# A change to a kernel

A Trainium2 kernel in Tile. Each change is traced through the code before it is run; then its result is given, and at the end why.

## The inputs

From the reference program:

~~~python
D_MODEL = 1024
BATCH = 1
SEQ = 512
DEPTH = 2
GRID_W = 64
CTX_LEN = 256
N_EVEN = (DEPTH + 1) // 2
N_ODD = DEPTH // 2
EPS = 1e-6
FOURIER_GROUPS = 4
FOURIER_GROUP_DIM = 128
FOURIER_WIDTH = FOURIER_GROUPS * FOURIER_GROUP_DIM
CONV_GROUPS = 4
CONV_WIDTH = 512
CONV_K = 3
EVEN_IN = FOURIER_WIDTH + 3 * CONV_WIDTH
EVEN_OUT = FOURIER_WIDTH + CONV_WIDTH
N_HEADS = 16
N_KV_HEADS = 4
GQA_GROUP = N_HEADS // N_KV_HEADS
HEAD_DIM = 64
Q_DIM = N_HEADS * HEAD_DIM
KV_DIM = N_KV_HEADS * HEAD_DIM
QKV_OUT = Q_DIM + 2 * KV_DIM
WINDOW = 128
ATT_BLOCK = 128
ROPE_BASE = 10000.0
ROPE_PAIRS_PER_AXIS = HEAD_DIM // 4
NEG_INF = -1e30
N_GROUPS = 4
EXPERTS_PER_GROUP = 8
N_EXPERTS = N_GROUPS * EXPERTS_PER_GROUP
TOP_K = 2
D_FF_EXPERT = 512
MOE_BLOCK = 128
kernel_name = "hybrid_fourier_conv_swa_hmoe_dit"
_drawn_inputs = setup_inputs
def setup_inputs(seed: int = 0) -> dict:
    key = jax.random.key(seed)
    ks = jax.random.split(key, 24)
    D = D_MODEL
    def nrm(k, shape, s):
        return jax.random.normal(k, shape, jnp.float32) * s
    return {
        "x": nrm(ks[0], (BATCH, SEQ, D), 1.0),
        "c": nrm(ks[1], (BATCH, D), 1.0),
        "ctx": nrm(ks[2], (BATCH, CTX_LEN, D), 1.0),
        "c_ctx": nrm(ks[3], (D,), 1.0),
        "w_mod": nrm(ks[4], (DEPTH, D, 6 * D), 0.5 * D ** -0.5),
        "b_mod": nrm(ks[5], (DEPTH, 6 * D), 0.01),
        "norm_mix_g": 1.0 + nrm(ks[6], (DEPTH, D), 0.02),
        "norm_ffn_g": 1.0 + nrm(ks[7], (DEPTH, D), 0.02),
        "w_in_even": nrm(ks[8], (N_EVEN, D, EVEN_IN), D ** -0.5),
        "conv_w": nrm(ks[9], (N_EVEN, CONV_K, CONV_WIDTH), CONV_K ** -0.5),
        "w_out_even": nrm(ks[10], (N_EVEN, EVEN_OUT, D), EVEN_OUT ** -0.5),
        "w_qkv": nrm(ks[11], (N_ODD, D, QKV_OUT), D ** -0.5),
        "q_norm_g": 1.0 + nrm(ks[12], (N_ODD, HEAD_DIM), 0.02),
        "k_norm_g": 1.0 + nrm(ks[13], (N_ODD, HEAD_DIM), 0.02),
        "sink_logit": nrm(ks[14], (N_ODD, N_HEADS), 1.0),
        "w_o": nrm(ks[15], (N_ODD, Q_DIM, D), Q_DIM ** -0.5),
        "w_router_g": nrm(ks[16], (DEPTH, D, N_GROUPS), D ** -0.5),
        "b_router_g": nrm(ks[17], (DEPTH, N_GROUPS), 0.01),
        "w_router_e": nrm(ks[18], (DEPTH, D, N_EXPERTS), D ** -0.5),
        "b_router_e": nrm(ks[19], (DEPTH, N_EXPERTS), 0.01),
        "w1": nrm(ks[20], (DEPTH, N_EXPERTS, D, D_FF_EXPERT), D ** -0.5),
        "w3": nrm(ks[21], (DEPTH, N_EXPERTS, D, D_FF_EXPERT), D ** -0.5),
        "w2": nrm(ks[22], (DEPTH, N_EXPERTS, D_FF_EXPERT, D), D_FF_EXPERT ** -0.5),
    }
def setup_inputs(seed=0):
    import zlib
    import numpy as np
    out = dict(_drawn_inputs(seed))
    spreads = {}
    factors = {'ctx': 2.875,
     'b_mod': 2.83,
     'norm_mix_g': 3.422,
     'norm_ffn_g': 3.579,
     'q_norm_g': 23.656,
     'k_norm_g': 22.098,
     'sink_logit': 8.0,
     'b_router_g': 31.098,
     'b_router_e': 7.757}
    for name, (base, spread) in spreads.items():
        noise = np.random.default_rng([zlib.crc32(name.encode()), seed]).standard_normal(out[name].shape)
        drawn = base * np.exp(spread * noise) if base else spread * noise
        out[name] = __import__('jax').numpy.asarray(drawn.astype(out[name].dtype))
    for name, factor in factors.items():
        out[name] = (out[name] * factor).astype(out[name].dtype)
    return out
~~~

## The kernel

This version passes the check below. Parts that the changes do not touch are left out, as marked.

~~~python
import math
from contextlib import contextmanager
import numpy as np
import concourse.bass as bass
import concourse.tile as tile
from concourse import mybir
from concourse.bass import ds
F32 = mybir.dt.float32
F32R = mybir.dt.float32r
BF = mybir.dt.bfloat16
I32 = mybir.dt.int32
AF = mybir.ActivationFunctionType
# ... lines 13 to 16 left out
D = 1024
# ... lines 18 to 33 left out
def host_constants():
    c = np.zeros((128, NCST), np.float32)
    def put(n, v):
        a, b = CST[n]
        c[:, a:b] = v
    p = np.arange(128)
    put("ident", np.eye(128))
    put("iota", p[None, :])
    put("pcol", p[:, None])
    put("gw", np.arange(4, 0, -1)[None, :])
    put("ew", np.arange(8, 0, -1)[None, :])
    put("blk", (np.arange(6) + 1)[None, :])
    def dft(n, scale):
        a = 2 * np.pi * (np.outer(np.arange(n), np.arange(n)) % n) / n
        return np.cos(a) * scale, np.sin(a) * scale
    def radix(n, r, scale):
        k = np.arange(128)[:, None, None] * (r * np.arange(128)[None, None, :] + np.arange(r)[None, :, None]) % n
        t = 2 * np.pi * k / n
        return np.ascontiguousarray(np.stack([np.cos(t) * scale, -np.sin(t) * scale], 2).reshape(128, -1)).astype(np.float32)
# ... lines 53 to 70 left out
def body(tc, I, out, upto=None, dbg=None):
    nc = tc.nc
    V, S, G, T, Y = nc.vector, nc.scalar, nc.gpsimd, nc.tensor, nc.sync
    def pool(name, bufs=1, side="left", space=None):
        kw = dict(name=name, bufs=bufs, reuse_waits="tile")
        if space is None:
            kw["side"] = side
        else:
            kw["space"] = space
        g = tc.tile_pool(**kw)
        p = g.__enter__()
        p_close[id(p)] = g
        return p
    p_close = {}
    @contextmanager
    def in_order(*engines, chain=None):
        bb = nc.cur_bb.bb
        n0 = len(bb.instructions)
        yield
        prev = {} if chain is None else chain
        for i in bb.instructions[n0:]:
            if i.engine in engines:
                if i.engine in prev:
                    tc.add_manual_dep(i, prev[i.engine], mybir.DependencyInfo(mybir.DependencyClass.NoSync, mybir.DependencyReason.DATA), reason="order")
                prev[i.engine] = i.name
    def close(*ps):
        for p in ps:
            p_close.pop(id(p)).__exit__(None, None, None)
# ... lines 99 to 101 left out
    small = pool("small", 2)
# ... lines 103 to 119 left out
    epst = stat.tile([128, 1], F32, name="epst")
    V.memset(epst, EPS)
    rsq = stat.tile([128, 2, 4], F32, name="rsq")
    def slot(i, shape, dt=F32):
        return R0.tile(shape, dt, name=f"w{i}")
    def rstd_steps(ss, n, div, bias=None, out=None):
        v = small.tile([128, n], F32, name=f"rv{n}")
        V.tensor_scalar(v, ss, 1.0 / div, EPS if bias is None else bias, op0=ALU.mult, op1=ALU.add)
        s = small.tile([128, n], F32, name=f"rs{n}")
        S.activation(s, ss, AF.Sqrt, bias=epst if bias is None else bias, scale=1.0 / div)
        yield
        r = small.tile([128, n], F32, name=f"rr{n}")
        V.reciprocal(r, s)
        t = small.tile([128, n], F32, name=f"rt{n}")
        V.scalar_tensor_tensor(t, r, -0.5, r, op0=ALU.mult, op1=ALU.mult)
        V.tensor_mul(t, t, v)
        r2 = small.tile([128, n], F32, name=f"rq{n}") if out is None else out
# ... lines 137 to 140 left out
    def rows_and_logits(m, xm, hq, a2, b2, ws, crow, route, h2dst, wk, psum):
# ... lines 142 to 144 left out
        ss = small.tile([128, 1], F32, name="ss")
        if last:
            s0 = small.tile([128, 1], F32, name="s0")
            r0 = small.tile([128, 1], F32, name="rb")
            S.activation(h2[:, 0:512], xm[:, 0:512], AF.Square, accum_out=s0)
            V.tensor_scalar(r0, s0, 1.0 / D, EPS, op0=ALU.mult, op1=ALU.add)
            if not parts:
                G.tensor_mul(h2[:, 0:512], xm[:, 0:512], a2[:, 0:512])
            yield
        hT = wk.tile([128, 8, 128], F32, name="hT")
        for hf in range(2):
# ... lines 156 to 158 left out
            S.copy(hT[:, hf * 4:hf * 4 + 4, :], p)
# ... lines 160 to 164 left out
        else:
            S.activation(h2, xm, AF.Square, accum_out=ss)
            if not parts:
                G.tensor_mul(h2, xm, a2)
            r = rstd_of(ss, 1, D)
        if parts:
            hi, lo = h2dst[m]
            S.activation(hi, xm, AF.Copy, scale=r)
# ... lines 173 to 176 left out
            else:
                route.lower.append(rest)
        else:
            V.scalar_tensor_tensor(h2, h2, r, b2, op0=ALU.mult, op1=ALU.add)
            route.wrote = (S if last else G).dma_start(h2dst[m * 128:(m + 1) * 128, :], h2)
# ... lines 182 to 189 left out
        def f(shape, dt=F32):
            n = math.prod(shape[1:])
            w = n if dt in (F32, I32) else (n + 1) // 2
            r = next(r for r in room if r[1] + w <= r[0].shape[1])
            v = r[0][0:shape[0], r[1]:r[1] + w]
            r[1] += w
            if dt != F32:
                v = v.bitcast(dt)[:, 0:n]
            if len(shape) > 2:
                ax = "abcd"[:len(shape) - 1]
                v = v.rearrange(f"p ({' '.join(ax)}) -> p {' '.join(ax)}", **dict(zip(ax[1:], shape[2:])))
            return v
# ... lines 202 to 206 left out
    class Route:
        def __init__(self, NT, tb, t, psum, acc, spill, quads=0):
# ... lines 209 to 212 left out
            self.lower = []
# ... lines 214 to 322 left out
        def rest(self, psum):
# ... lines 324 to 443 left out
            tot = t([128, 1])
            V.tensor_reduce(tot, lim, axis=AX.X, op=ALU.add)
            V.tensor_copy(tb["tot"], tot)
# ... lines 447 to 490 left out
    def overflow(layer, NT, tb, wt, w7, w8, mps, near, n_it):
        with tc.If(n_it > 0):
# ... lines 493 to 499 left out
            with tc.For_i(0, n_it, 1) as it:
# ... lines 501 to 524 left out
                else:
# ... lines 526 to 536 left out
                    G.indirect_dma_start(out=xo, out_offset=None, in_=h2_d, in_offset=bass.IndirectOffsetOnAxis(ap=gi[:, 0:1], axis=0),
# ... lines 538 to 569 left out
                for m in range(NT):
# ... lines 571 to 576 left out
                    for hf in range(2):
# ... lines 578 to 581 left out
                        V.tensor_add(near["x1"][m][:, hs], near["x1"][m][:, hs], tmp)
# ... lines 583 to 588 left out
    def tc_value(ap, lo, hi):
        return nc.values_load(ap, min_val=lo, max_val=hi, skip_runtime_bounds_check_because="bounded by the shapes")
    def moe(layer, NT, tb, ring, mp, mps, near):
# ... lines 592 to 605 left out
        after = dict(zip(order, order[1:]))
# ... lines 607 to 613 left out
        for i in range(len(at), 3 * NE):
            at.append(at[i - nslot])
        def fill(n=nslot):
            if near["spill"] or not loaded[0]:
                load(n)
            else:
                with in_order(mybir.EngineType.SP, chain=loads):
                    load(n)
        def load(n):
            while queue:
# ... lines 624 to 634 left out
                for ab in pair:
                    name, t = names[j][ab], ring[at[i + ab % 2]]
                    if wn == "w2" and j == last:
                        w = src[wn][layer, name].rearrange("o (p k) f -> (o p) k f", p=128)
                        v = t.rearrange("p (k f) -> p k f", k=4)
                        for h, a, b in ((0, 0, 4), (1, 0, 2), (1, 2, 4)) if NT == 4 else ((0, 0, 4), (1, 0, 4)):
                            hs = slice(h * 512, h * 512 + 512)
                            todo.append((h * 4 + a, v[:, a:b, hs], w[:, a:b, hs]))
                    else:
                        w = src[wn][layer, name].rearrange("o (p k) f -> (o p) (k f)", p=128)
                        for a, b in ((0, 4), (4, 6), (6, 8)) if wn == "w3" and j == last and NT == 4 else ((0, 4), (4, 8)):
                            todo.append((a, t[:, a * 512:b * 512], w[:, a * 512:b * 512]))
# ... lines 647 to 649 left out
                for _, t, w in todo:
                    issued.append(Y.dma_start(t, w).ins)
                    if j == last or 12 < len(issued) <= 24:
                        tc.add_manual_dep(issued[-1], issued[-2].name,
                                          mybir.DependencyInfo(mybir.DependencyClass.NoSync, mybir.DependencyReason.DATA), reason="order")
                    if len(issued) in near["held"]:
                        tc.add_manual_dep(issued[-1], near["held"][len(issued)].ins.name,
                                          mybir.DependencyInfo(mybir.DependencyClass.Sync, mybir.DependencyReason.DATA), reason="pace")
                    if 2 < len(issued) <= (14 if near["spill"] else 8):
                        tc.add_manual_dep(issued[-1], issued[-3].name,
                                          mybir.DependencyInfo(mybir.DependencyClass.Sync, mybir.DependencyReason.DATA), reason="pace")
        X, OT, Yr = {}, {}, {}
        def gather(j):
            return G.indirect_dma_start(out=near["xg"], out_offset=None, in_=h2_d,
# ... lines 664 to 669 left out
        def tokens_slots(j):
# ... lines 671 to 674 left out
            S.copy(oh, p)
            return oh
        def take(oh, hf):
            if near["h2"]:
# ... lines 679 to 684 left out
                S.copy(near["xr"][:, hf * 512:hf * 512 + 512], p)
            return near["xr" if near["h2"] else "xg"].rearrange("t (p k) -> t k p", k=8)
        def turn(j, xr, hf):
# ... lines 688 to 693 left out
            else:
                S.copy(X[j][:, hf * 4:hf * 4 + 4, :], p)
        def modulate(out, p, k):
            return S.activation(out, p, AF.Identity, bias=near["md"][:, 0, k:k + 1], scale=near["md"][:, 1, k:k + 1])
        def rows(j, hf, py_, between=lambda: None):
            ys = py_[hf]
            hs = slice(hf * 512, hf * 512 + 512)
            if split(j):
                yc = mp.tile([128, 512], F32, name="sg", bufs=2)
                V.scalar_tensor_tensor(yc, py_[0], near["gsc"][:, j + hf:j + hf + 1], near["grow"][1][:, hs], op0=ALU.mult, op1=ALU.mult)
                ys = py_[1 - hf]
                V.scalar_tensor_tensor(ys, py_[0], tb["gs"][:, j + hf:j + hf + 1], near["grow"][0][:, hs], op0=ALU.mult, op1=ALU.mult)
                V.tensor_add(ys, ys, yc)
            elif NT > 4:
                yc = mp.tile([128, 512], F32, name="sg", bufs=2)
                V.scalar_tensor_tensor(yc, ys, near["gsc"][:, j:j + 1], near["grow"][1][:, hs], op0=ALU.mult, op1=ALU.mult)
                V.scalar_tensor_tensor(ys, ys, tb["gs"][:, j:j + 1], near["grow"][0][:, hs], op0=ALU.mult, op1=ALU.mult)
                V.tensor_add(ys, ys, yc)
            elif j == last:
                Yr[j, hf] = [mp.tile([128, 512], F32, name="sg", bufs=2)]
                V.scalar_tensor_tensor(Yr[j, hf][0], ys, tb["gs"][:, j:j + 1], near["grow"][0][:, hs], op0=ALU.mult, op1=ALU.mult)
                return between()
            else:
                V.scalar_tensor_tensor(ys, ys, tb["gs"][:, j:j + 1], near["grow"][0][:, hs], op0=ALU.mult, op1=ALU.mult)
            Yr[j, hf] = [mp.tile([128, 512], F32R, name=f"y{hf}{i}", bufs=2 if both else 1) for i in range(2)]
            hi = S.copy(Yr[j, hf][0], ys)
            between()
            V.tensor_sub(Yr[j, hf][1], ys, Yr[j, hf][0].bitcast(F32))
            return hi
        def add(js, hf, m):
            xs = near["x1"][m][:, hf * 512:hf * 512 + 512]
            p = mps.tile([128, 512], F32, name="cp", bufs=2)
            js = js if isinstance(js, tuple) else (js,)
            for n, j in enumerate(js):
                for i, y in enumerate(Yr[j, hf]):
                    ot = OT[j][:, m * 128:(m + 1) * 128]
                    T.matmul(p, ot if len(Yr[j, hf]) > 1 else ot.bitcast(F32), y, start=n == 0 and i == 0, stop=n == len(js) - 1 and y is Yr[j, hf][-1])
            return V.tensor_add(xs, xs, p)
        both = NT > 4
        n_it = []
        PE = mybir.EngineType.PE
        chain = {}
# ... lines 736 to 744 left out
        def beyond():
            free = [ring[i] for i in at[3 * NE - nslot:3 * NE - 2]]
            overflow(layer, NT, tb, free[:4], *free[4:], mps, near, n_it[0] if n_it else tc_value(tb["tot"][0:1, 0:1], 0, 12))
            chain.clear()
# ... lines 749 to 752 left out
        def step(n):
            js = steps[n]
            j, end = js[0], n + 1 == len(steps)
            nj = None if end else steps[n + 1][0]
            ne = len(members(j))
            sl = 128 // ne
            H, P1, HT = {}, {}, {}
            banks = ("yp", "p") if any(len(x) > 1 for x in steps[:n]) else ("p", "yp")
            todo = [] if end and near["late"] else due(end)
            if near["late"]:
# ... lines 763 to 769 stand in the diff
                        issued.append(d.ins)
            def adds(k):
                for _ in range(min(k, len(todo))):
                    add(*todo.pop(0))
            with in_order(PE, chain=chain):
                for i, wn in enumerate(("w1", "w3")):
                    for b in js:
                        if b != j and i == 0:
                            X[b] = mp.tile([128, 8, 128], F32, name="xt", bufs=2 if both else 1)
# ... lines 779 to 794 left out
                        if i == 0:
                            H[b] = mp.tile([128, 512], F32, name="sg", bufs=2)[:, cs]
                            si = S.activation(H[b], ps[:, cs], AF.Silu)
# ... lines 798 to 805 left out
            if end and near["late"]:
                return last_step(j, H[j], P1[j], banks)
            for b in js:
                hm = V.tensor_mul(H[b], H[b], P1[b])
            if near["late"] and n == len(steps) - 2:
                near["late"].gains(hm.ins)
            with in_order(PE, chain=chain):
                def middle(b):
                    nk = 2 if split(b) else 4
                    hv = H[b].rearrange("t (p k) -> t k p", k=nk)
# ... lines 816 to 819 left out
                    S.copy(HT[b][:, 0:nk], p[:, 0:nk])
# ... lines 821 to 848 left out
                for b in js:
# ... lines 850 to 854 left out
                    for c, (hf, q) in enumerate([] if split(b) else [(h, k) for h in range(2) for k in range(4)] if end
# ... lines 856 to 860 left out
                        if end and not near["late"]:
                            if c == 3:
                                rows(j, 0, py_)
# ... lines 864 to 870 left out
                    if not end:
                        for hf in range(2):
                            rows(b, hf, py_)
                            left[hf].append(b)
# ... lines 875 to 879 left out
        def last_step(j, H, P1, banks):
            L_, D_ = near["late"], mybir.EngineType
            f = near["xg"]
            acc, hv = {}, H.rearrange("t (p k) -> t k p", k=4)
            def part(m, hf, js, place=None, stop=False):
                if place:
                    acc[m, hf] = mps.tile([128, 512], F32, name=place, bufs=2 if place == "cp" else 1)
                ys = [(x, y) for x in js for y in Yr[x, hf]]
                for c, (x, y) in enumerate(ys):
                    T.matmul(acc[m, hf], OT[x][:, m * 128:(m + 1) * 128], y, start=bool(place) and c == 0, stop=stop and c == len(ys) - 1)
            def put(m, hf):
                xs = near["x1"][m][:, hf * 512:hf * 512 + 512]
                near["done"] = V.tensor_add(xs, xs, acc[m, hf])
            def whole(m, hf):
                part(m, hf, left[hf] + [j], "cp", True)
                put(m, hf)
# ... lines 896 to 900 left out
            def scaled_rows(hf):
                V.tensor_mul(py_[hf], py_[hf], f[:, hf * 512:hf * 512 + 512])
                S.copy(Yr[j, hf][0], py_[hf])
            def lower(hf):
                V.tensor_sub(Yr[j, hf][1], py_[hf], Yr[j, hf][0].bitcast(F32))
            with in_order(D_.DVE, D_.Activation, chain=chain):
                V.tensor_scalar(f, near["grow"][0], tb["gs"][:, j:j + 1], None, op0=ALU.mult)
                V.scalar_tensor_tensor(f, near["grow"][1], near["gsc"][:, j:j + 1], f, op0=ALU.mult, op1=ALU.add)
# ... lines 909 to 921 stand in the diff
                for q in range(4):
                    T.transpose(p[:, q, :], hv[:, q, :], ident)
                HT = mp.tile([128, 4, 128], F32, name="ht", bufs=2)
                S.copy(HT, p)
# ... lines 926 to 971 stand in the diff
                near["held"].update({i: gather(0) for i in (13,)})
            one_hot(0)
            if near["h2"]:
                for f in near["lower"]:
                    lo = f()
                    tc.add_manual_dep(lo.ins, near["mark"].ins.name,
                                      mybir.DependencyInfo(mybir.DependencyClass.NoSync, mybir.DependencyReason.DATA), reason="order")
                    near["mark"] = lo
            with in_order(mybir.EngineType.PE, chain=near["chain"]):
# ... lines 981 to 991 left out
            with tc.issue_after(near["mark"].ins):
# ... lines 993 to 996 left out
            with in_order(mybir.EngineType.PE, mybir.EngineType.DVE):
                if not near["late"]:
                    rows(last, 1, py_, lambda: [near["done"](m, 0, add(last, 0, m)) for m in range(2, NT)])
# ... lines 1000 to 1004 left out
    fdp = pool("fdp")
    sil = fdp.tile([128, 8, 32], F32, name="sil")
    G.memset(sil, 0.0)
    craw = fdp.tile([128, 2, 8], F32, name="craw")
# ... lines 1009 to 1011 left out
    bm = fdp.tile([128, 512], F32, name="bm")
    G.memset(bm, 0.0)
    class ModFeed:
        def __init__(self, groups, psum_tile, whole=True):
            self.whole = whole
# ... lines 1017 to 1020 left out
        def load(self, i):
            if self.ld < len(self.todo):
# ... lines 1023 to 1025 left out
                for h in ((0, 1), (1, 2)) if self.whole and self.ld == 3 else ((0, 2),):
                    r = (Y if self.ld < 4 or not self.whole else G).dma_start(w[:, h[0]:h[1]], src[:, h[0]:h[1]])
                self.wt[self.ld] = (w, i)
                self.ld += 1
                return r.ins
        def step(self, again=-1):
# ... lines 1032 to 1036 left out
            if q == 0:
                bsrc = I["b_mod"][l, g * 2048:(g + 1) * 2048].rearrange("(q n) -> q n", q=4)
                for s in range(2):
                    G.dma_start(bm[s:128:32, :], bsrc)
            first, last = (q == 0, q == 3) if self.whole else (True, True)
# ... lines 1042 to 1048 left out
            if again is not None:
# ... lines 1050 to 1052 left out
            if q == 3:
                for s in range(2):
                    G.dma_start(mod_d[l, s, g * 2048:(g + 1) * 2048].rearrange("(q n) -> q n", q=4), bm[s:128:32, :])
    class SumFeed:
# ... lines 1057 to 1067 left out
        def tile(self):
            self.at += 1
            return self.rooms[self.at % len(self.rooms)].tile([128, D], F32, name="mw", bufs=2)
        def load(self):
            if self.ld < len(self.todo):
                v, k = self.todo[self.ld]
                self.ld += 1
                self.w.append(self.tile())
                G.dma_start(self.w[-1], I["w_mod"][self.layer].rearrange("(p k) n -> p k n", k=8)[:, k, v * D:(v + 1) * D])
# ... lines 1077 to 1090 left out
        def finish(self, v):
            ps, b = psB([128, 512]), self.tile()
            rows = b[0:64:32, 0:512]
            G.dma_start(rows, I["b_mod"][self.layer, v * D:(v + 1) * D].rearrange("(q n) -> q n", q=2))
# ... lines 1095 to 1098 left out
            G.dma_start(mod_d[self.layer, 0, v * D:(v + 1) * D].rearrange("(q n) -> q n", q=2), rows)
    xsrc = [I["x"][0, m * 128:(m + 1) * 128, :] for m in range(4)] + [I["ctx"][0, m * 128:(m + 1) * 128, :] for m in range(2)]
    pp = pool("ps0", space=PSUM)
    def psA(shape):
        return pp.tile(shape, F32, name="A", bufs=2)
# ... lines 1104 to 1113 left out
    def load_x():
        if len(xts) < 6:
            xts.append(st.tile([128, D], F32, name="xt", bufs=4))
            queue.append(Y.dma_start(xts[-1], xsrc[len(xts) - 1]).ins)
# ... lines 1118 to 1121 left out
    for i in range(2):
        queue.append(feed.load(i))
# ... lines 1124 to 1129 left out
    for m in range(6):
        xt = xts[m]
        ss = small.tile([128, 1], F32, name="ss")
        S.activation(psA([128, D]), xt, AF.Square, accum_out=ss)
# ... lines 1134 to 1137 left out
        for hf in range(2):
# ... lines 1139 to 1141 left out
            if hf:
                S.copy(dst[:, hf * 4:hf * 4 + 4, c0:c0 + 128], p)
# ... lines 1144 to 1147 left out
        if m == 1:
            load_x()
            load_x()
            for i in range(2, 4):
                queue.append(feed.load(i))
            for a, b in zip(queue, queue[1:]):
                tc.add_manual_dep(b, a.name, mybir.DependencyInfo(mybir.DependencyClass.NoSync, mybir.DependencyReason.DATA), reason="order")
    for i in range(2):
        feed.step(None)
    wraw = slot(0, [128, 8, 512])
    for c0, c1 in ((0, 128), (128, 512)):
        Y.dma_start(wraw[:, :, c0:c1], wv[:, :, c0:c1])
# ... lines 1160 to 1164 left out
    p = psA([64, 8, 128])
# ... lines 1166 to 1175 left out
    def split_pre(g):
        w = wraw[:, :, g * 128:(g + 1) * 128]
        S.copy(wpre[:, g, 0], w)
        (V if g else G).tensor_sub(wpre[:, g, 1], w, wpre[:, g, 0].bitcast(F32))
    for s, xn in ((0, xnl), (1, xnc)):
        if s == 0:
            split_pre(0)
        for k in range(8):
            E = G if s or k > 4 else V
            if s == 0 and k > 4:
                V.tensor_scalar(hhi[s][:, k, :], xn[:, k, :], A1[:, s, k:k + 1], AB[:, s, 0, k:k + 1], op0=ALU.mult, op1=ALU.add)
            else:
                mm["hi", s, k] = S.activation(hhi[s][:, k, :], xn[:, k, :], AF.Identity, bias=AB[:, s, 0, k:k + 1], scale=A1[:, s, k:k + 1])
            E.tensor_scalar(xn[:, k, :], xn[:, k, :], A1[:, s, k:k + 1], AB[:, s, 0, k:k + 1], op0=ALU.mult, op1=ALU.add)
            E.tensor_sub(hlo[s][:, k, :], xn[:, k, :], hhi[s][:, k, :].bitcast(F32))
    close(st)
    ym = [R1a.tile([128, 2, 8, 256], F32R, name=f"r{i}") for i in range(2)]
    def put_y(g, pieces):
        if len(ym) == 2:
            ym.append(R1a.tile([128, 2, 8, 256], F32R, name="r2"))
        for i, v in enumerate(pieces):
            S.copy(ym[i][:, 0, g, :], v)
# ... lines 1198 to 1217 left out
    def proj_pre():
        ps = [psA([128, L + LC]) for _ in range(2)]
        for s in range(2):
            for g in range(2):
                if s == 0 and g == 1:
                    with tc.issue_after(mm["hi", 0, 4].ins):
# ... lines 1224 to 1228 left out
            if s == 0:
                with tc.issue_after(mm["last"].ins):
                    feed.step()
        return ps
    def proj(wr):
        ps = psA([128, L + LC])
        for kh in range(2):
            w = wr(kh * 4)
            whi = tp.tile([128, 4, 128], F32R, name="whi", bufs=3)
            S.copy(whi, w)
# ... lines 1239 to 1246 left out
    def four_a(g):
        ps = pre[g] if g < 2 else proj(lambda k0: wraw[:, k0:k0 + 4, g * 128:(g + 1) * 128])
        aT = tp.tile([128, L + LC + 4], F32, name="t3", bufs=2)
        S.copy(aT[:, 0:L + LC], ps)
        return aT
    def four_b(g, aT):
        U = fp.tile([128, 6, 256], F32, name="U")
        for mm in range(3):
# ... lines 1255 to 1258 left out
            S.copy(U[:, 2 * mm:2 * mm + 2, :], p)
# ... lines 1260 to 1275 left out
        ps = psA([128, L + LC])
# ... lines 1277 to 1286 left out
    for g in range(4):
        aT = four_a(g)
        if g:
            with tc.issue_after(mm["last"].ins):
                feed.step()
        if g == 0:
            with tc.issue_after(mm["last"].ins):
                sums = SumFeed(1, (2, 3, 4, 5), sp)
        if prev is not None:
# ... lines 1296 to 1304 left out
    def router_loads(layer, t, E, places):
# ... lines 1306 to 1313 left out
        for s_, place in enumerate(places):
            md.append(place.rearrange("p (a k) -> p a k", a=2))
# ... lines 1316 to 1319 left out
    for j in range(4):
        wr4 = wconv[j]
        pc = proj(lambda k0: wr4[:, k0:k0 + 4, 1, :])
        if prev is not None:
            four_b(3, prev)
            prev = None
            close(fp)
# ... lines 1327 to 1332 left out
        S.copy(csb[:, 0:L + LC], pc)
# ... lines 1334 to 1336 left out
        if j == 2:
            wout = load_wout(0, 3)
            whl0 = [slot(2, [128, 8, 512], F32R)]
            for k in range(8):
                S.copy(whl0[0][:, k, :], wout[:, k, :])
            rw0 = fdp.tile([128, 512], F32, name="bm")
            rw0 = router_loads(0, rw0, G, [rw0[:, 336:352], rw0[:, 352:368]])
# ... lines 1344 to 1347 left out
        S.activation(z[:, 1:1 + N2], u[:, 1:1 + N2], AF.Copy, scale=cw[:, 1, j:j + 1])
# ... lines 1349 to 1353 left out
        if j == 3:
            whl0.append(slot(1, [128, 8, 512], F32R))
# ... lines 1356 to 1362 left out
    close(cp, tp, sp, hp)
    def mixer_out(layer, NT, lhs, raws, whls, x1, psA, psB, hq, rq, mk_route, h2dst, mdp, rw=None):
        if rw is None:
# ... lines 1366 to 1383 left out
        for hf in range(2):
            wraw, whl = raws(hf), whls[hf]
            for j in range(8 if wraw is not None else 0):
                S.copy(whl[0][:, j, :], wraw[:, j, :])
                V.tensor_sub(whl[1][:, j, :], wraw[:, j, :], whl[0][:, j, :].bitcast(F32))
            rl = {}
            def tile(m):
                nonlocal gr, a2, b2, gfr, route
                s = 0 if m < 4 else 1
                if m in (0, 4):
                    gr = row(rq, "gr", mod_d[layer, s, 2 * D + hf * 512:2 * D + hf * 512 + 512], Y if hf or layer else G, bufs=2)
                    if hf and NT > 4:
                        E = G if m else Y
                        if m:
                            a2 = gfr
                        else:
                            a2 = row(hq, "a2", mod_d[layer, s, 4 * D:5 * D], E)
                            gfr = row(rq, "gfr", I["norm_ffn_g"][layer])
                            V.scalar_tensor_tensor(a2, a2, 1.0, gfr, op0=ALU.add, op1=ALU.mult)
                            t = row(hq, "h2", mod_d[layer, 1, 4 * D:5 * D], bufs=3)
                            V.scalar_tensor_tensor(gfr, t, 1.0, gfr, op0=ALU.add, op1=ALU.mult)
                        b2 = row(hq, "b2", mod_d[layer, s, 3 * D:4 * D], E)
                    if not hf:
                        router(s)
                if hf:
                    if m == 0:
                        route = mk_route()
                    rl[m] = rows_and_logits(m, x1[m], hq, a2, b2, ws[s], crow[s], route, h2dst, rq, psB)
                    if m == NT - 1:
                        next(rl[m])
                ps = psA([128, 512])
                for j in range(8):
                    if j == 4:
                        yield
                    for i, (a, b) in enumerate(((0, 0), (1, 0), (0, 1))):
                        T.matmul(ps, lhs(m, a, j), whl[b][:, j, :], start=j == 0 and i == 0, stop=j == 7 and i == 2)
                if layer == 0 and hf == 0 and m < 2:
                    feed.step()
                hs = slice(hf * 512, hf * 512 + 512)
                V.tensor_mul(ps, ps, gr)
                V.tensor_add(x1[m][:, hs], x1[m][:, hs], ps)
                yield
# ... lines 1426 to 1430 left out
            PE, DVE = mybir.EngineType.PE, mybir.EngineType.DVE
            chain = {}
            going = []
            for m in range(NT):
                with in_order(*((PE, DVE) if m else (PE,)), chain=chain):
# ... lines 1436 to 1440 left out
                    going = [g for g in going if next(g, 0) is None]
                    if m > 0:
                        next(rl[m - 1])
                    for a, b in zip(cuts, cuts[1:]):
                        if b == m:
                            going.append(route.tiles(a, b))
                            next(going[-1])
            with in_order(PE, DVE, chain=chain):
                next(rl[m])
                going = [g for g in going if next(g, 0) is None]
                next(rl[m])
                going.append(route.tiles(cuts[-2], NT))
# ... lines 1453 to 1455 left out
        route.md, route.chain = mds[0], chain
# ... lines 1457 to 1459 left out
    tb = {"gate": lst.tile([128, 2, 6], F32, name="gate"), "pos": lst.tile([128, 12], F32, name="pos"),
          "tok": lst.tile([128, 17], F32, name="tok"), "gs": lst.tile([128, 18], F32, name="gs"),
          "gi": lst.tile([128, 17], I32, name="gi"), "even": lst.tile([1, 16], I32, name="even"), "odd": lst.tile([1, 16], I32, name="odd"),
          "tot": lst.tile([128, 1], I32, name="tot")}
    x1p = pool("x1p", side="right")
    x1 = [x1p.tile([128, D], F32, name=f"x{m}") for m in range(6)]
# ... lines 1466 to 1468 left out
    for m in range(6):
        Y.dma_start(x1[m], xsrc[m])
    rt0 = []
    def mk_route0():
        rt0.append(slot(0, [128, 4096]))
        return Route(6, tb, carve(rt0[0]), psB, lambda sh: pp.tile(sh, F32, name="M", bufs=1), 1)
    route = mixer_out(0, 6, lambda m, a, j: ym[m // 2][:, a, j, (m % 2) * 128:(m % 2) * 128 + 128],
                      lambda hf: load_wout(1, 0) if hf else None, [whl0, [R1b.tile([128, 8, 512], F32R, name=f"r{i}") for i in (3, 4)]],
                      x1, psA, psB, hq, rq, mk_route0, h2_d, rq, rw0)
    close(rq, hq, pp)
# ... lines 1479 to 1494 left out
    def shifted(mp, tb, n, m):
        r = [tb["tok"]]
        for i in range(1, n):
            r.append(mp.tile([128, 17], F32, name=f"tok{i}"))
# ... lines 1499 to 1507 left out
    def split_to(wraw, whi, wlo, E, ks=range(8)):
        for k in ks:
            S.copy(whi[:, k, :], wraw[:, k, :])
            E.tensor_sub(wlo[:, k, :], wraw[:, k, :], whi[:, k, :].bitcast(F32))
        return [(whi[:, k, :], wlo[:, k, :]) for k in range(8)]
    wkv = []
    wraw = r0.rearrange("p (k n) -> p k n", k=8)
    class Late:
# ... lines 1516 to 1519 left out
        def gains(self, ins):
            bb = nc.cur_bb.bb
            n0 = len(bb.instructions)
            gains()
            tc.add_manual_dep(bb.instructions[n0], ins.name, mybir.DependencyInfo(mybir.DependencyClass.NoSync, mybir.DependencyReason.DATA), reason="order")
        def weights(self):
            return [Y.dma_start(wraw[:, h * 4:h * 4 + 4], qkv[:, h * 4:h * 4 + 4, 1024:1536]) for h in range(2)]
        def cast(self, a, b):
            if not a:
                wkv.append((slot(1, [128, 8, 512], F32R), slot(2, [128, 8, 512], F32R)))
# ... lines 1530 to 1539 stand in the diff
            V.tensor_scalar(rsq[:, m, 2:3], rsq[:, m, 0:1], 1.0 / D, EPS, op0=ALU.mult, op1=ALU.add)
# ... lines 1541 to 1547 stand in the diff
    hfs = []
    scaled = []
    def modulated(m, xn, hf_, psum):
        s = 0 if m < 4 else 1
        xv = xn.rearrange("t (p k) -> t k p", k=8)
        for hf in range(2):
            p = psum([128, 4, 128])
            for q in range(4):
                T.transpose(p[:, q, :], xv[:, hf * 4 + q, :], ident)
            for q in range(4):
                k = hf * 4 + q
                if hf:
                    scaled.append(S.activation(hf_[:, k, :], p[:, q, :], AF.Identity, bias=AB[:, s, 0, k:k + 1], scale=A1[:, s, k:k + 1]))
                else:
                    V.tensor_scalar(hf_[:, k, :], p[:, q, :], A1[:, s, k:k + 1], AB[:, s, 0, k:k + 1], op0=ALU.mult, op1=ALU.add)
    near = {"chain": route.chain, "quads": 0, "late": Late(), "h2": None, "spill": 1, "x1": x1, "xg": mx_[:, 0, :], "grow": [mx_[:, 1, :], mx_[:, 2, :]],
            "iota": slots_iota(mp)}
    G.memset(near["xg"], 0.0)
# ... lines 1566 to 1588 left out
        for i in range(1, 3):
            V.tensor_scalar(near["tok"][i][:, FIXED:17], tb["tok"][:, FIXED:17], -256.0 * i, None, op0=ALU.add)
    run(rest0)
    close(mps, R1b, R1a, mp)
    pp = pool("ps1", space=PSUM)
    kvp = pool("kvp")
    ap_ = pool("att")
    ro = pool("ro")
    rot = ro.tile([128, 2, 4, 2, 64], F32, name="rot")
# ... lines 1598 to 1603 stand in the diff
        w = slot(i, [128, 8, 512])
        Y.dma_start(w, qkv[:, :, c0:c0 + 512])
        return w
    def split_w(wraw):
        lo, hi = [[wp.tile([128, 640], F32R, name="P", bufs=16)[:, 0:512] for _ in range(8)] for _ in range(2)]
        for k in range(8):
            S.copy(hi[k], wraw[:, k, :])
        for k in range(8):
            V.tensor_sub(lo[k], wraw[:, k, :], hi[k].bitcast(F32))
        return list(zip(hi, lo))
# ... lines 1614 to 1620 stand in the diff
        return pp.tile(shape, F32, name="B", bufs=3)
    def qk_norm_rope(ps, nh, a, m, wk, rope, dst):
        n = nh * 64
        sq = wk.tile([128, n], F32, name="sq")
        S.activation(sq, ps, AF.Square)
        ss = small.tile([128, nh], F32, name=f"ss{nh}")
        V.tensor_reduce(ss, sq.rearrange("p (h d) -> p h d", d=64), axis=AX.X, op=ALU.add)
        r = rstd_of(ss, nh, 64)
        o = wk.tile([128, n], F32, name="qo")
        ov = o.rearrange("p (h d) -> p h d", d=64)
        pv = ps.rearrange("p (h d) -> p h d", d=64)
        if rope:
# ... lines 1633 to 1639 left out
            G.tensor_add(o, o, t)
# ... lines 1641 to 1643 left out
        S.copy(dst[:, :, 0].bitcast(F32R), dst[:, :, 1])
        (G if nh == 8 and m < 2 else V).tensor_sub(dst[:, :, 1], dst[:, :, 1], dst[:, :, 0])
    def toks(m):
        return (0, slice(m * 128, (m + 1) * 128)) if m < 4 else (1, slice((m - 4) * 128, (m - 3) * 128))
    def proj_qkv(m, whl, order):
        ps = psA([128, 512])
        st, ms = toks(m)
        for i, (h, b) in enumerate(order((hhi, 0), (hlo, 0), (hhi, 1))):
            for k in range(8):
                T.matmul(ps, h[st][:, k, ms], whl[k][b], start=k == 0 and i == 0, stop=k == 7 and i == 2)
        return ps
    def st_norm(m):
        if m < 2:
            hf_ = hfs[m]
        else:
            xn = cb.tile([128, D], F32, name="xn", bufs=2)
            ss = small.tile([128, 1], F32, name="ss")
            S.activation(xn, x1[m], AF.Square, accum_out=ss)
            S.activation(xn, x1[m], AF.Copy, scale=rstd_of(ss, 1, D))
            hf_ = cb.tile([128, 8, 128], F32, name="hf")
            modulated(m, xn, hf_, psB)
        st, ms = toks(m)
        hi = S.copy(hhi[st][:, :, ms], hf_)
        if m == 0:
            tc.add_manual_dep(scaled[4].ins, hi.ins.name, mybir.DependencyInfo(mybir.DependencyClass.NoSync, mybir.DependencyReason.DATA), reason="order")
        (G if m else V).tensor_sub(hlo[st][:, :, ms], hf_, hhi[st][:, :, ms].bitcast(F32))
# ... lines 1670 to 1676 stand in the diff
            qk_norm_rope(ps[:, 0:256], 4, 1, m, wk, m < 4, kk)
            kro[m] = kk
        if m < 5:
            after(cb)
        else:
            late_kv.append(after)
    def st_kt(m):
        ms = slice(m * 128, (m + 1) * 128)
        for part in range(2):
            p = psB([64, 4, 128])
            for g in range(4):
                T.transpose(p[:, g, :], kro[m][:, g, part], ident)
# ... lines 1689 to 1702 stand in the diff
    wp = pool("wp1", side="right")
    wq = {}
    qro = {}
    def st_q(G_, m):
        if m == 0:
            raw = raw0 if G_ == 0 else load_qkv(G_ * 512, 3)
            wq[G_] = split_to(raw, slot(1, [128, 8, 512], F32R), slot(2, [128, 8, 512], F32R), V) if G_ else split_w(raw)
            qS.append(slot(3 * G_, [128, 8, L], F32R))
            while late_kv:
                late_kv.pop(0)(qp)
        ps = proj_qkv(m, wq[G_], lambda *a: a)
# ... lines 1714 to 1716 left out
    def st_qt(G_, m):
        for hf in range(2):
# ... lines 1719 to 1721 left out
            (S.copy if hf else V.tensor_copy)(qS[G_][:, hf * 4:hf * 4 + 4, m * 128:(m + 1) * 128], p)
    band = ap_.tile([128, 640], F32, name="band")
# ... lines 1724 to 1727 left out
    sink = ap_.tile([128, 16], F32, name="sink")
    Y.dma_start(sink, brow(I["sink_logit"][0]))
    nsink = ap_.tile([128, 16], F32, name="nsink")
# ... lines 1731 to 1738 left out
    def s_begin(n):
        nm = small.tile([128, 8], F32, name="nm")
        ls = small.tile([128, 8], F32, name="ls")
        st_[n] = [[], nm, ls, None, None]
    def s_head(n, c):
# ... lines 1744 to 1746 left out
        P = wp.tile([128, 640], F32, name="P", bufs=16)
        Ps.append(P)
        ps = psA([128, 1024]) if n else psB([128, 512])
        for o0, k0, w in pieces:
            for part in range(2):
                T.matmul(ps[:, o0:o0 + w], qS[G_][:, c, b * 128:(b + 1) * 128], kS[part][:, 2 * G_ + c // 4, k0:k0 + w],
                         start=part == 0, stop=part == 1)
        w = len(kt) * 128
        hd = G_ * 8 + c
        V.tensor_tensor_reduce(out=ps[:, 0:w], in0=ps[:, 0:w], in1=bnd, op0=ALU.add, op1=ALU.min,
                               scale=1.0, scalar=nsink[:, hd:hd + 1], accum_out=nm[:, c:c + 1])
        S.activation(P[:, 0:w], ps[:, 0:w], AF.Exp, bias=nm[:, c:c + 1], scale=-1.0, accum_out=ls[:, c:c + 1])
    for i in range(8):
        st_q(i // 4, i % 4)
        if i < 2:
            st_kt(4 + i)
# ... lines 1763 to 1768 left out
    close(qp)
    ohi, olo = [hpl.tile([128, 8, L], F32R, name=n) for n in ("hhi", "hlo")]
    av = slot(1, [128, 8, 512])
    def s_end(n):
        G_ = n // 4
        nm, ls = st_[n][1:3]
        es = small.tile([128, 8], F32, name="es")
# ... lines 1776 to 1782 left out
    def pv_tile(n, t):
# ... lines 1784 to 1790 left out
        for gl in range(2):
# ... lines 1792 to 1796 left out
            (V.tensor_copy if gl and t % 2 else S.copy)(d, p.rearrange("p i q -> p (i q)"))
            pt.append(d)
        st_[n].append(pt)
    def pv_mm(n, t):
# ... lines 1801 to 1806 left out
        for gl in range(2):
            T.matmul(po[gl * 64:gl * 64 + 64, :], vts[kt[t]][:, (2 * G_ + gl) * 64:(2 * G_ + gl) * 64 + 64], pt[gl],
                     start=t == 0, stop=t == nk - 1)
    scale = {}
    def pv_scale(n):
# ... lines 1812 to 1817 left out
        scale[n] = av[:, 4 + n % 2]
        S.copy(scale[n], p.rearrange("p i q -> p (i q)"))
    def pv_end(n):
        G_, b = divmod(n, 4)
        po, o = st_[n][3], scale[n]
# ... lines 1823 to 1825 left out
        S.copy(hs, ov)
        V.tensor_sub(olo[:, G_ * 4:G_ * 4 + 4, b * 128:(b + 1) * 128], ov, hs.bitcast(F32))
    s_end(0)
    with in_order(mybir.EngineType.PE):
        for n in range(1, 9):
# ... lines 1831 to 1833 left out
                for c in (((0, 1), (2, 3), (4, 5), (6, 7), ()) if n % 4 < 2 else ((0, 1), (2,), (3, 4), (5,), (6, 7)))[i] if n < 8 else ():
                    s_head(n, c)
                if n == 1 and i < 2:
                    st_qt(1, 2 + i)
                pv_tile(n - 1, i)
                pv_mm(n - 1, i - 1)
                if i == 0:
                    pv_scale(n - 1)
            pv_mm(n - 1, 4)
# ... lines 1843 to 1849 stand in the diff
        for gl in range(2):
            for G_ in range(2):
                Y.dma_start(t[gl * 64:gl * 64 + 64, G_ * 4:G_ * 4 + 4, :], wov[gl, :, G_, :, hf * 512:(hf + 1) * 512])
        return t
    R1 = pool("R1")
    h2p = pool("h2p", side="right")
    h2hi = h2p.tile([128, 2, D], F32R, name="h2hi")
    h2lo = R1.tile([128, 4, D], F32R, name="r2")
# ... lines 1858 to 1861 left out
    def mk_route1():
        rt1.append(slot(1, [128, 4096]))
        return Route(4, tb, carve(rt1[0]), psB, lambda sh: pp.tile(sh, F32, name="O", bufs=1), 0, QUADS)
    route = mixer_out(1, 4, lambda m, a, j: (olo if a else ohi)[:, j, m * 128:(m + 1) * 128],
                      lambda hf: load_wo(hf, 1 if hf else 2), [[R1.tile([128, 8, 512], F32R, name=f"r{i}") for i in (0, 1)]] * 2,
                      x1, psA, psB, hq, rq, mk_route1, h2s, R1)
    close(rq, hq, pp)
# ... lines 1869 to 1872 left out
    def store(m, hf, _):
        hs = slice(hf * 512, hf * 512 + 512)
        Y.dma_start(out[0, m * 128:(m + 1) * 128, hs], x1[m][:, hs])
    near = {"chain": route.chain, "quads": QUADS, "done": store, "late": None, "held": {}, "h2": h2s, "md": route.md, "lower": route.lower, "spill": 0, "x1": x1, "grow": [mp.tile([128, D], F32, name="grow")], "iota": slots_iota(mp)}
# ... lines 1877 to 1885 left out
    close(mps, R1, mp, h2p, hpl, x1p, lst, R0, small, stat)
# ... lines 1887 to 1894 left out
    data = {n: np.ascontiguousarray(inputs[n]) for n in _INS}
# ... lines 1896 to 1904 left out
~~~

## The check

Each version is built for the chip and then run in the instruction-level simulator with its race detector on. The run must end, and the outputs must be finite and agree with the reference within bounds. A version can fail by a data race, a semaphore race, a deadlock, NaN or inf, wrong values, a read of memory that it has not written, or a refusal by the build. The simulator fills memory that was never written with NaN and refuses most reads of bytes that still belong to an earlier tile. Tile gives a tile its slot at its first write; tiles of one tag take their slots in the order in which the code first writes them, while other ready work may be reordered; a deadlock over slots is found when the kernel is built.

## Change 1, to the kernel above

~~~diff
--- before.py
+++ after.py
@@ -763,7 +763,8 @@
                 if n == len(steps) - 8:
                     near["late"].loads()
                 if n == len(steps) - 2:
-                    n_it.append(tc_value(tb["tot"][0:1, 0:1], 0, 12))
+                    with in_order(PE, mybir.EngineType.DVE, chain=chain):
+                        n_it.append(tc_value(tb["tot"][0:1, 0:1], 0, 12))
                 if end:
                     for d in near["late"].weights():
                         tc.add_manual_dep(d.ins, issued[-1].name, mybir.DependencyInfo(mybir.DependencyClass.NoSync, mybir.DependencyReason.DATA), reason="order")
@@ -909,13 +910,13 @@
                 OT[j] = mp.tile([128, D], F32R, name="xt", bufs=2)
                 for h in range(NT // 2):
                     V.tensor_scalar(OT[j][:, h * 256:h * 256 + 256], near["iota"], near["tok"][h][:, j:j + 1], None, op0=ALU.is_equal)
-                S.activation(small.tile([128, 1], F32, name="rs1"), H[:, 0:1], AF.Sqrt, bias=epst, scale=0.0)
                 V.tensor_mul(H, H, P1)
             beyond()
             y0 = mp.tile([128, 2, 512], F32R, name="xt", bufs=2)
             Yr[j, 0] = [y0[:, 0], y0[:, 1]]
             Yr[j, 1] = [mp.tile([128, 512], F32R, name=f"y1{i}", bufs=2) for i in range(2)]
             with in_order(D_.PE, D_.DVE, D_.Activation, D_.Pool):
+                S.activation(small.tile([128, 1], F32, name="rs1"), epst, AF.Sqrt)
                 part(0, 0, left[0], "cp")
                 part(0, 1, left[1], "cp")
                 p = mps.tile([128, 4, 128], F32, name="tp", bufs=2)
@@ -926,46 +927,46 @@
                 part(1, 0, left[0], banks[0] + "0")
                 py_ = [mps.tile([128, 512], F32, name=f"{banks[1]}{i}") for i in range(2)]
                 down(0)
-                L_.cast(0, 2)
                 scaled_rows(0)
                 part(1, 1, left[1], banks[0] + "1")
                 down(1)
-                L_.cast(2, 4)
-                L_.lower(0, 4)
                 lower(0)
+                scaled_rows(1)
+                L_.cast(0, 4)
                 part(0, 0, [j], stop=True)
-                scaled_rows(1)
                 put(0, 0)
                 L_.square(0, 0)
-                L_.cast(4, 6)
+                lower(1)
+                part(0, 1, [j], stop=True)
                 part(1, 0, [j], stop=True)
-                lower(1)
+                part(1, 1, [j], stop=True)
+                put(0, 1)
+                L_.square(0, 1)
+                L_.bias(0)
                 put(1, 0)
                 L_.square(1, 0)
-                part(0, 1, [j], stop=True)
-                put(0, 1)
-                L_.square(0, 1)
-                part(1, 1, [j], stop=True)
-                L_.bias(0)
                 L_.step(0)
                 put(1, 1)
-                whole(2, 0)
                 L_.square(1, 1)
                 L_.step(0)
+                L_.rows(0)
                 L_.bias(1)
                 L_.step(1)
-                L_.rows(0)
-                whole(2, 1)
+                whole(2, 0)
                 L_.step(1)
                 L_.rows(1)
-                L_.cast(6, 8)
-                L_.lower(4, 8)
+                L_.lower(0, 4)
+                whole(2, 1)
                 whole(3, 0)
                 whole(3, 1)
                 L_.first(0)
-                for m, hf in ((4, 0), (4, 1), (5, 0), (5, 1)):
-                    whole(m, hf)
+                L_.cast(4, 8)
+                L_.lower(4, 8)
+                whole(4, 0)
+                whole(4, 1)
                 L_.first(1)
+                whole(5, 0)
+                whole(5, 1)
         def run(rest):
             X[0] = mp.tile([128, 8, 128], F32, name="xt", bufs=2 if both else 1)
             if not near["h2"]:
@@ -1530,10 +1531,12 @@
                 self.xn, self.hf = near["grow"], [mx_[:, 3], near["xg"]]
                 self.steps = [rstd_steps(rsq[:, m, 1:2], 1, D, rsq[:, m, 2:3], rsq[:, m, 3:4]) for m in range(2)]
             for k in range(a, b):
-                S.copy(wkv[0][0][:, k, :], wraw[:, k, :])
+                (S.copy if a else G.tensor_copy)(wkv[0][0][:, k, :], wraw[:, k, :])
         def lower(self, a, b):
             for k in range(a, b):
-                G.tensor_sub(wkv[0][1][:, k, :], wraw[:, k, :], wkv[0][0][:, k, :].bitcast(F32))
+                sub = G.tensor_sub(wkv[0][1][:, k, :], wraw[:, k, :], wkv[0][0][:, k, :].bitcast(F32))
+                if not k:
+                    tc.add_manual_dep(sub.ins, self.scaled.name, mybir.DependencyInfo(mybir.DependencyClass.Sync, mybir.DependencyReason.DATA), reason="pace")
         def square(self, m, hf):
             S.activation(mp.tile([128, 512], F32, name="sg", bufs=2), x1[m][:, hf * 512:hf * 512 + 512], AF.Square, accum_out=rsq[:, m, hf:hf + 1])
         def bias(self, m):
@@ -1541,7 +1544,7 @@
         def step(self, m):
             next(self.steps[m])
         def rows(self, m):
-            S.activation(self.xn[m], x1[m], AF.Copy, scale=rsq[:, m, 3:4])
+            self.scaled = S.activation(self.xn[m], x1[m], AF.Copy, scale=rsq[:, m, 3:4]).ins
         def first(self, m):
             hfs.append(self.hf[m].rearrange("p (k t) -> p k t", k=8))
             modulated(m, self.xn[m], hfs[m], lambda shape: mps.tile(shape, F32, name="tp", bufs=2))
@@ -1598,6 +1601,7 @@
     gqk = ro.tile([128, 2, 64], F32, name="gqk")
     with tc.issue_after(near["done"].ins):
         rotary()
+    vp = pool("vp")
     cb = pool("cb")
     hpl = pool("hpl", side="right")
     def load_qkv(c0, i):
@@ -1614,7 +1618,7 @@
     hhi = [hpl.tile([128, 8, L], F32R, name="hhi")]
     hlo = [hpl.tile([128, 8, L], F32R, name="hlo")]
     kS = [kvp.tile([128, 4, L + LC], F32R, name=f"kS{i}") for i in range(2)]
-    vts = [kvp.tile([128, 256], F32, name=f"v{m}") for m in range(6)]
+    vts = [vp.tile([128, 256], F32, name=f"v{m}") for m in range(6)]
     def psA(shape):
         return pp.tile(shape, F32, name="A", bufs=2)
     def psB(shape):
@@ -1670,7 +1674,12 @@
     kro = {}
     late_kv = []
     def st_kv(m):
-        ps = proj_qkv(m, [(wkv[0][0][:, k, :], wkv[0][1][:, k, :]) for k in range(8)], lambda a, b, c: (a, c, b) if m else (a, b, c))
+        if m == 0:
+            ps = psA([128, 512])
+            for k in range(8):
+                T.matmul(ps, hfs[0][:, k, :], wraw[:, k, :], start=k == 0, stop=k == 7)
+        else:
+            ps = proj_qkv(m, [(wkv[0][0][:, k, :], wkv[0][1][:, k, :]) for k in range(8)], lambda a, b, c: (a, c, b) if m else (a, b, c))
         def after(wk):
             S.copy(vts[m], ps[:, 256:512])
             kk = cb.tile([128, 4, 2, 64], F32, name="kk", bufs=2) if m < 4 else x1p.tile([128, 8, 2, 64], F32, name=f"x{m}")[:, 0:4]
@@ -1689,14 +1698,16 @@
             S.copy(kS[part][0:64, :, ms], p)
             (V.tensor_copy)(kS[part][64:128, :, ms], p)
     raw0 = load_qkv(0, 3)
+    chain = {}
     for i in range(8):
         if i == 4:
             hc = slot(0, [128, 2, 8, LC], F32R)
             hhi.append(hc[:, 0])
             hlo.append(hc[:, 1])
-        for f, d in ((st_norm, 0), (st_kv, 1), (st_kt, 3)):
-            if 0 <= i - d < (4 if f is st_kt else 6):
-                f(i - d)
+        with in_order(mybir.EngineType.PE, chain=chain):
+            for f, d in ((st_norm, 0), (st_kv, 1), (st_kt, 3)):
+                if 0 <= i - d < (4 if f is st_kt else 6):
+                    f(i - d)
     close(cb)
     qS = []
     qp = pool("qp")
@@ -1843,7 +1854,7 @@
             pv_end(n - 1)
             if n < 8:
                 s_end(n)
-    close(wp, ro, ap_, kvp, fdp)
+    close(wp, vp, ro, ap_, kvp, fdp)
     wov = I["w_o"][0].rearrange("(G gl i d) n -> gl d G i n", G=2, gl=2, i=4)
     def load_wo(hf, i):
         t = slot(i, [128, 8, 512])
~~~

### Trace

1. Hunks in order.
 - `step`: the `tc_value` register load goes inside `in_order(PE, DVE, chain=chain)`.
 - `last_step`: the Sqrt into tag `rs1` now reads `epst` and comes after `beyond()`. The parts, puts, casts, squares and steps are permuted; cast ranges become (0,4) and (4,8).
 - `Late`: `cast(0,…)` runs as `G.tensor_copy`. `lower` at k=0 gets a Sync dependency on `self.scaled`, which `rows` sets.
 - New left pool `vp` holds `vts` (6 tiles of 1 KiB per partition).
 - `st_kv(0)`: 8 fp32 matmuls of `hfs[0]` with `wraw`.
 - The i loop is put under a PE chain.
 - The close list gains `vp`.

2. `tc_value` under `in_order`. PE and DVE instructions it appends get NoSync edges behind earlier chain entries. `chain` holds only PE names at that point, so DVE has no predecessor. The next `in_order(PE, chain=chain)` follows it, and `in_order(D_.DVE, D_.Activation, chain=chain)` puts the first later DVE instruction behind it. The value read, `tb["tot"]`, was written by routing (`V.tensor_copy(tb["tot"], tot)`), long before. All edges point back in code order, so no cycle arises.

3. The Sqrt: input `epst` [128,1], output [128,1], both SBUF fp32. `V.memset(epst, EPS)` is its writer. `rs1` has 2 buffers; first writes run preload, steps[0], steps[1]. The third needs the preload's slot, which nobody reads, so it frees on completion. Nothing else read the old result.

4. Accumulation groups. (0,0) and (0,1) take the two `cp` slots; (1,0) and (1,1) take `banks[0]+"0"` and `+"1"`. Each tile is its own bank, so the `start` of one does not clear another's bits; the Trainium skill's PSUM page confines that clearing to one bank. Each gets `part(left, place)` and later `part([j], stop=True)` before its `put`. In the new order these puts are put(0,0), put(0,1), put(1,0), put(1,1). Every one has its closing part ahead. `whole(2,0)` reuses the `cp` slot of (0,0) after put(0,0), `whole(2,1)` that of (0,1) after put(0,1), and so on to (5,1).

5. Could the in-order chains cross? PE `part(0,0,[j])` needs `lower(0)` on DVE, which needs the ACT copy of `scaled_rows(0)`; all precede it. `part(0,1,[j])` needs `lower(1)`, which needs `scaled_rows(1)` after `down(1)`. On DVE, `put(0,0)` stands before `lower(1)` and waits for `part(0,0,[j])`, which precedes `part(0,1,[j])` on PE. No wait points forward.

6. Norm pieces. `square(0,0)` and `square(0,1)` each follow their put. `bias(0)` reads `rsq[:,0,0:1]`, and `step(0)` reads columns 1 and 2. The generator is advanced twice for m=0 and twice for m=1, as before the edit, so it cannot run out. `rows(0)` follows the second `step(0)`, and `rows(1)` the second `step(1)`. `rows` overwrites `near["grow"]`, which the two operations that build `f` read ahead of it. `hf[1]` is `xg`, the same bytes as `f`; its last reader is the multiply in `scaled_rows(1)`, ahead of `first(1)`.

7. `cast` and `lower`. `cast(0,4)` has a=0: it appends `wkv` and builds `self.steps` before any `step`. It writes k=0..3 on Pool, and `cast(4,8)` writes 4..7 on ACT. `lower` covers 0..3 and 4..7 after them. Operands are SBUF fp32 in, F32R out; Pool already wrote F32R through `G.tensor_sub`, so memory and output type are fine. Is a Pool copy rounded the way ACT rounds? The Trainium skill does not say. `lower` takes the residue from the stored value, whichever engine stored it, and V.tensor_copy into F32R is used for `qS`. `self.scaled` exists when k=0 comes: both `rows` calls precede `lower(0,4)`, and it names `rows(1)` by then. Pool waits on ACT, and ACT's later `cast(4,8)` does not wait on that Pool work.

8. `first(1)` now precedes `whole(5,*)`. `scaled[4]` is the first ACT instruction of `modulated(1)` and has a NoSync edge behind `hi`, the copy into `hhi[0]` traced later. Could `hi` wait for space that `whole(5,*)` still holds, and `whole(5,*)` wait for `scaled[4]`? PE's transposes in `first(1)` need the two `tp` slots of `first(0)`, drained by its own V and ACT operations ahead of `scaled[4]`. DVE's share of `first(1)` needs only the hf=0 transposes. Then `whole(5,0)` and `whole(5,1)` use `cp`, `OT` and `Yr`, none read or written by `scaled[4]`. So they finish without it, and `hi` can get its room.

9. `st_kv(0)`. lhsT is `hfs[0][:,k,:]`, [128 channels,128 tokens]; rhs is `wraw[:,k,:]`, [128,512]; output [128,512] fp32 fits one bank. `wraw` holds columns 1024:1536 with the same (p k) split, via `weights()`. Casts write `wkv`, not `wraw`, so the raw values survive. start at k=0, stop at k=7. The result equals the split product to better accuracy.

10. Are those bytes still held? `wraw` views `r0`; its allocation is left out. The printed new slot 0 tile is `hc` at i=4, traced after `st_kv(0)` at i=1, and a release depends on all accessors. `raw0` takes slot 3. `hfs[0]` is `mx_[:,3]`, already read after `close(mps, R1b, R1a, mp)` by `st_norm(0)`; the new reader lengthens its life. A deadlock would need `st_kv(0)` to wait for a tile placed on those bytes. It needs only a PSUM "A" tile, `hfs[0]` and `wraw`, and it is the first PE work of the new chain, since `st_norm(0)` and `st_norm(1)` have no transposes. Later tiles on those bytes simply wait for it.

11. `vp`. The left stack is `kvp`, `att`, `ro`, `vp`, `cb`; the same 6 KiB moves from `kvp`, so the sum is unchanged apart from position. `cb` and `qp` close first, then `vp`, then `ro`: the stack order holds. `att` and `ro` sit 6 KiB lower. If `rot` lands on `mx_`, it waits for step 10's matmuls, which do not need `rot`.

12. The PE chain over i. i=1: st_kv(0). i=3: st_norm(3), st_kv(2), st_kt(0). i=6: st_kv(5), st_kt(3). `B` has 3 slots and `A` 2, and first writes follow code order, which the chain also follows. st_kv(5)'s `after` is postponed to `late_kv`, flushed in `st_q` before its own `psA`. st_kt(3) needs kro[3], computed from st_kv(3). `kk` with 2 buffers: kk(2) waits for st_kt(0) at i=3, and the PE work ahead of that, st_norm(3) and st_kv(2), does not need kk(2). Closed.

13. No fault stands. The riskiest new access is the late read of `wraw` and `hfs[0]` by `st_kv(0)`. It is closed by releases that wait for all accessors. Remaining doubt lies in the unprinted allocation of `r0` and `mx_` and in the Pool copy. A pass is forecast.

Verdict before the run: it passes the check (chance of passing: 80 in 100).

### Result

The version passed the check.

## Why change 1 passed

A near version read memory that it had not written, or went out of bounds:

~~~text
RuntimeError: Attempt to read data for sbuf tensor w1_5954 (id: 476) accessed memory that's potentially conflicting with
  - w1_2786 (line 124, 
~~~

From that version to this one:

~~~diff
--- before.py
+++ after.py
@@ -956,5 +956,5 @@
                 L_.step(1)
                 L_.rows(1)
-                L_.lower(0, 8)
+                L_.lower(0, 4)
                 whole(2, 1)
                 whole(3, 0)
@@ -962,4 +962,5 @@
                 L_.first(0)
                 L_.cast(4, 8)
+                L_.lower(4, 8)
                 whole(4, 0)
                 whole(4, 1)
~~~

It holds because every k slice of `wkv[0][0]` is written before it is read. `cast` writes the rounded weights and `lower` subtracts them from `wraw`. In this version `L_.cast(0, 4)` comes long before `L_.lower(0, 4)`, and `L_.cast(4, 8)` stands directly before `L_.lower(4, 8)`. The read of slices 4 to 7 therefore gets a read-after-write dependency on the `S.copy` that fills them.

The near version differs only there: it has `L_.lower(0, 8)` ahead of `L_.cast(4, 8)`. Its `G.tensor_sub` for k = 4 to 7 reads slices that no earlier instruction in the code has written, so the copies that follow can only be ordered after the reads.

The tile named in the message, `w1_5954`, has the name that `slot(1, …)` gives. That is likely `wkv[0][0]`. The bytes it read still count as those of an earlier tile of that tag, `w1_2786`. The message is cut off and does not print the reading instruction.

The rule comes from the stated check, which refuses a read of bytes that still belong to an earlier tile. The code fixes which read came too early.

The trace in hindsight. The forecast was right. Step 7 decided the nearest risk: `cast(4,8)` "writes 4..7 on ACT" and "`lower` covers 0..3 and 4..7 after them". Recounted, four slices are cast and then lowered, twice, so all eight are covered. The step gave this one clause and did not name it as the place most likely to break; step 13 chose the late read of `wraw` and `hfs[0]` instead. The pass settles, for the simulator, the Pool copy into F32R left open in step 7 and the doubt over the unprinted allocations of `r0` and `mx_` in steps 10 and 13. How Pool rounds on the chip stays open.

To carry over. When a change splits or reorders a loop that fills a tile and a loop that reads it, compare the index ranges call by call: each range must have been written earlier in the code than its read, because a write placed later does not feed that read.
